# A change to a kernel

A Trainium2 kernel in raw Bass. Each change is traced through the code before it is run; then its result is given, and at the end why.

## The inputs

From the reference program:

~~~python
D_MODEL = 1024
BATCH = 1
SEQ = 512
DEPTH = 2
DEC_BATCH = 8
DEC_SEQ = 4
PAST_LEN = 256
PAGE_SIZE = 128
N_A = DEPTH // 2
N_B = DEPTH - N_A
RWKV_HEAD = 64
RWKV_H = D_MODEL // RWKV_HEAD
LORA_DECAY = 64
LORA_A = 64
LORA_V = 32
LORA_G = 160
GN_EPS = 64e-5
N_HEADS = 16
HEAD_DIM = 64
N_KV = 4
GROUP = N_HEADS // N_KV
CMP_STRIDE = 16
CMP_LEN = 2 * CMP_STRIDE
CMP_HID = 2 * HEAD_DIM
SEL_BLOCK = 64
N_SEL = 16
WINDOW = 512
Q_BLOCK = 64
QROW_BUDGET = 256
D_FF = 2816
RMS_EPS = 1e-6
NEG_INF = -1e30
FORCED_SCORE = 1e4
kernel_name = 'yoco_rwkv7_nsa_macaron_step'
RWKV_PARAMS = ('rw_mu', 'rw_w_rkv', 'rw_w0', 'rw_w1', 'rw_w2', 'rw_a0', 'rw_a1', 'rw_a2',
               'rw_g1', 'rw_g2', 'rw_k_k', 'rw_k_a', 'rw_r_k', 'rw_lnx_w', 'rw_lnx_b', 'rw_w_o')
~~~

The reference program's inputs, by name, type and shape:

~~~text
x_prompt: float32 [1, 512, 1024]
x_sample: float32 [8, 4, 1024]
cache_cs: float32 [20, 128, 4, 4, 64]
cache_win: float32 [8, 256, 2, 4, 64]
state_shift: float32 [1, 8, 1024]
state_wkv: float32 [1, 8, 16, 64, 64]
page_table: int32 [8, 2]
norm_g: float32 [2, 3, 1024]
ffn_w_in: float32 [2, 2, 1024, 5632]
ffn_w_out: float32 [2, 2, 2816, 1024]
rw_mu: float32 [1, 6, 1024]
rw_w_rkv: float32 [1, 3, 1024, 1024]
rw_w0: float32 [1, 1024]
rw_w1: float32 [1, 1024, 64]
rw_w2: float32 [1, 64, 1024]
rw_a0: float32 [1, 1024]
rw_a1: float32 [1, 1024, 64]
rw_a2: float32 [1, 64, 1024]
rw_g1: float32 [1, 1024, 160]
rw_g2: float32 [1, 160, 1024]
rw_k_k: float32 [1, 1024]
rw_k_a: float32 [1, 1024]
rw_r_k: float32 [1, 16, 64]
rw_lnx_w: float32 [1, 1024]
rw_lnx_b: float32 [1, 1024]
rw_w_o: float32 [1, 1024, 1024]
rw_v0: float32 [0, 1024]
rw_v1: float32 [0, 1024, 32]
rw_v2: float32 [0, 32, 1024]
kv_norm_g: float32 [1024]
kv_w: float32 [1024, 1536]
cmp_pos: float32 [2, 32, 64]
cmp_w1: float32 [2, 2048, 128]
cmp_w2: float32 [2, 128, 64]
b_w_in: float32 [1, 1024, 1072]
b_w_o: float32 [1, 1024, 1024]
final_g: float32 [1024]
~~~

## The kernel

This version passes the check below. Parts that the changes do not touch are left out, as marked.

~~~python
import math
from contextlib import ExitStack
import numpy as np
import concourse.bass as bass
from concourse import mybir
F32 = mybir.dt.float32
F32R = mybir.dt.float32r
I32 = mybir.dt.int32
ALU = mybir.AluOpType
ACT = mybir.ActivationFunctionType
AX = mybir.AxisListType.X
P = 128
D = 1024
DT = D // P
SEQ, DEC_B, DEC_T = 512, 8, 4
TOK = SEQ + DEC_B * DEC_T
# ... lines 17 to 21 left out
OUT_BUF = D
NH, HD, NKV = 16, 64, 4
PAST, PAGE = 256, 128
NPG = PAST // PAGE
CH = 64
# ... lines 27 to 51 left out
S_A, S_R, S_B, S_K, S_V, S_XR, S_XK = (i * SLOT for i in (1, 2, 3, 4, 5, 6, 7))
# ... lines 53 to 57 left out
CHB = S_XR
# ... lines 59 to 73 left out
SBUF = ATT
# ... lines 75 to 86 left out
    return tuple(x for n, c in enumerate("ABCD")
                 for x in ((f"in{c}{f}", FT_IN[n] // 2, True), (f"out{c}{f}", DT // 2, True)))
# ... lines 89 to 102 left out
C_ID, C_ONE, C_BLK, C_HSEL, C_RESET = 0, 128, 256, 384, 512
C_MP = C_RESET + TOK
C_MD = C_MP + 9 * 64
C_I = C_MD + 5 * 32
# ... lines 107 to 110 left out
NPAR = 22
C_ALL = C_PAR + NPAR * 8
M_STRICT, M_INCL, M_LOW, M_UP = 0, 1, 2, 3
# ... lines 114 to 120 stand in the diff
def turns_to(S):
    return sum(3 if x % 4 < 2 else 5 for x in range(S))
SLOPES = [float(np.exp2(np.float32(-8.0 * (h + 1) / NH))) for h in range(NH)]
def constants():
# ... lines 125 to 127 left out
    same = (np.arange(P)[:, None] // HD) == (np.arange(P)[None, :] // HD)
    c[:, C_BLK:C_BLK + P] = same
    hs = np.zeros((P, DT, NH), np.float32)
    for ft in range(DT):
# ... lines 132 to 141 left out
    for n, m in enumerate(mp):
        c[:, C_MP + n * CH:C_MP + (n + 1) * CH] = np.tile(m, (2, 1))
# ... lines 144 to 149 left out
    c[:, C_I:C_I + CH] = np.tile(np.eye(CH), (2, 1))
# ... lines 151 to 176 left out
    rows = np.zeros((P, 10), np.float32)
# ... lines 178 to 185 left out
        self.engine, self.sem, self.n = engine, sem, 0
# ... lines 187 to 192 left out
def program(nc, I, O):
    with ExitStack() as ctx:
        def sb(name, shape, dt=F32):
            return ctx.enter_context(nc.sbuf_tensor(name, shape, dt))
        def sem(name):
            return ctx.enter_context(nc.semaphore(name))
# ... lines 199 to 214 left out
        const = sb("const", [P, C_ALL])
        sg = sb("sg", [P, 2, TOK])
        wc = sb("wc", [P, DT, 16])
        st = sb("st", [P, DT, HD])
# ... lines 219 to 225 left out
        pst = ctx.enter_context(nc.psum_tensor("banks", [P, 8, 512], F32))
        def ar(off, *shape, p0=0, p1=P):
            n = 1
            for x in shape:
                n *= x
            v = arena[p0:p1, off:off + n]
            if len(shape) == 2:
                v = v.rearrange("p (a b) -> p a b", a=shape[0])
            elif len(shape) == 3:
                v = v.rearrange("p (a b c) -> p a b c", a=shape[0], b=shape[1])
            elif len(shape) == 4:
                v = v.rearrange("p (a b c d) -> p a b c d", a=shape[0], b=shape[1], c=shape[2])
            return v
# ... lines 239 to 267 left out
        ident = const[:, C_ID:C_ID + P]
# ... lines 269 to 281 left out
        t_a, t_r, t_b, t_k, t_v = (ar(x, DT, TOK) for x in (S_A, S_R, S_B, S_K, S_V))
# ... lines 283 to 288 left out
        expand = ar(G2 + 1024, D, p0=32, p1=48)
        bc = ar(BC, TOK, p0=32, p1=48)
        gn_rows = ar(S_K, TOK, p0=32, p1=48)
        shifts = ar(BC + TOK, DT, 9)
        tmp = [ar(LORA + n * TOK, TOK) for n in range(8)]
        EP, EN, EX, KR0, KK_, SQ, KP, RR0 = tmp
# ... lines 295 to 300 stand in the diff
        kslc, kwin = ar(KEYS, 2, TOK), ar(KEYS + 2 * TOK, 2, TOK)
        kvT = ar(KV, 12, TOK)
        cmpT = ar(CMPT, 4, 2, CMPTOK)
        cw1 = ar(CW1, 2, 16, P)
        chid = ar(CHID, 4, 2, 160)
        cpos, cw2, cred = ar(CSMALL, 2, 16), ar(CSMALL + 32, 2, HD), ar(CSMALL + 160, 2, P)
# ... lines 307 to 348 left out
        oh_done, o_split, keys_kept, eps_set = sem("oh_done"), sem("o_split"), sem("keys_kept"), sem("eps_set")
        x_in = [sem("x0_in"), sem("x1_in"), sem("x2_in"), sem("x3_in")]
# ... lines 351 to 372 stand in the diff
            sem("rows_in"), sem("kv_out"), sem("cache_cmp_in"), sem("cw_in"), sem("cprod"), sem("cred_done"))
        cmp_mm, cmp_ev, win_out = sem("cmp_mm"), sem("cmp_ev"), sem("win_out")
# ... lines 375 to 391 left out
        def _(sp):
# ... lines 393 to 399 left out
            def stream_split(name, src, c0=0, after=None, free=None):
                k0, n, ks = STAGES[name]
                cols = cols_of(name)
# ... lines 403 to 445 left out
        def _(pe):
# ... lines 447 to 620 left out
            def fill(b):
                if fills[b]:
                    pe.wait_ge(emptied[b], fills[b])
                fills[b] += 1
                return pst[:, 2 * b:2 * b + 2, :]
            def got(b):
                pe.wait_ge(emptied[b], fills[b])
# ... lines 628 to 695 left out
            def cols(h, q, c):
                o = (h % 2) * 512 + (h // 2) * 64
                return slice(64 * q, 64 * q + c), slice(o, o + c)
            def wide(ap):
# ... lines 700 to 708 stand in the diff
            def gram(b, lhs, rhs, u, c, nq):
                buf = wide(fill(b))
                for h0 in range(0, NH, 2):
                    for h, q in tiles_in_turn(h0, nq):
                        t0 = u * P + 64 * q
                        f = slice(64 * (h % 2), 64 * (h % 2) + 64)
                        r, co = cols(h, q, c)
                        last = mm(buf[r, co], lhs[f, h // 2, t0:t0 + c], rhs[f, h // 2, t0:t0 + c],
                                  start=True, stop=True)
                last.then_inc(filled[b], 1)
            def product(b, lhs, rhs, c, nq, signal=False, second=lambda: None):
                buf = wide(fill(b))
                for p in range(2):
                    if p:
                        second()
                    for h in range(p, NH, 2):
                        for q in range(nq):
                            r, co = cols(h, q, c)
                            last = mm(buf[r, co], lhs[r, co], rhs[r, co], start=True, stop=True)
                    if signal and p == 0:
                        last.then_inc(half_filled, 1)
# ... lines 730 to 737 stand in the diff
                gram(3, t_b, t_a, u, c, nq)
                gram(0, t_a, t_b, u, c, nq)
                gram(1, t_k, t_a, u, c, nq)
# ... lines 741 to 825 stand in the diff
                        r, co = cols(h, 0, 32)
                        o = (h % 2) * 512 + (h // 2) * 64
                        last = mm(buf[r, o:o + 64], AKT[r, co], V_[r, h * 64:h * 64 + 64], start=True, stop=True)
                    last.then_inc(filled[3], 1)
                    buf = fill(1).rearrange("p k (f x t) -> p k f x t", f=DT, x=2)
                    for b in range(DEC_B):
                        t0 = SEQ + DEC_T * b
# ... lines 833 to 836 left out
                    last.then_inc(filled[1], 1)
# ... lines 838 to 844 left out
                    for h in range(NH):
                        r, co = cols(h, 0, 32)
# ... lines 847 to 851 left out
                    for h in range(NH):
                        r, co = cols(h, 0, 32)
# ... lines 854 to 1094 left out
        def _(act):
# ... lines 1096 to 1103 left out
                def pair(i, begun=False):
                    if not begun:
                        split(name, i, 1)
                    finish(i, 0)
                    split(name, i + 1, 0)
                    finish(i, 1)
# ... lines 1110 to 1294 left out
            seen = [0, 0, 0, 0]
            def empty(b):
                seen[b] += 1
                act.wait_ge(filled[b], seen[b])
                return pst[:, 2 * b:2 * b + 2, :]
            def skip(*bs):
                for b in bs:
                    seen[b] += 1
# ... lines 1303 to 1346 left out
            for m in range(DT):
# ... lines 1348 to 1361 left out
                act.activation(SQ, SQ, ACT.Sqrt).then_inc(kkroot_done, 1)
            act.wait_ge(bonus_mm, DT)
            act.activation(halves(bc), pst[32:48, 6:8, 0:HALF], ACT.Copy).then_inc(bonus_done, 1)
            act.wait_ge(temps_free, DT)
            def flat(ap):
                return ap.rearrange("p b c -> p (b c)")
            halves_in = [0]
            def copy_halves(dst, rows, c):
                halves_in[0] += 1
                act.wait_ge(half_filled, halves_in[0])
                rows = rows if isinstance(rows, slice) else slice(0, rows)
                for p in range(2):
                    if p:
                        empty(0)
# ... lines 1376 to 1404 stand in the diff
                        f = slice(64 * p, 64 * p + 64)
                        ins = act.activation(y0[f].rearrange("p f x t -> p (f x t)"), buf[f, p, :], ACT.Copy)
                    ins.then_inc(emptied[1], 1)
                    skip(0)
                    act.activation(UU[0:32], flat(empty(2)[0:32]), ACT.Copy).then_inc(emptied[2], 1)
# ... lines 1410 to 1412 left out
            for ft in range(DT):
                skip(ft % 2)
                act.wait_ge(emptied[ft % 2], seen[ft % 2])
                act.activation(t_a[:, ft, :], t_r[:, ft, :], ACT.Square).then_inc(gn_sq, 1)
            act.activation(halves(gn_rows), empty(0)[32:48, :, 0:HALF], ACT.Sqrt, bias=eps[32:48, 1:2],
                           scale=1.0 / HD).then_inc(emptied[0], 1)
# ... lines 1419 to 1463 left out
            for n in range(10):
                act.wait_ge(vt_mm, n + 1)
                b = n % 4
                if n < 8:
                    dst, m = (v_slc, v_win)[n // 4][:, n % 4, :], P
                else:
                    dst, m = v_new[:, n - 8, :], 32
# ... lines 1471 to 1550 left out
        def _(dve):
# ... lines 1552 to 1561 left out
                def pair(i, begun=False):
                    if not begun:
                        split(name, i, 1)
                    finish(i, 0)
                    split(name, i + 1, 0)
                    finish(i, 1)
# ... lines 1568 to 1789 left out
            def empty(b):
                seen[b] += 1
                dve.wait_ge(filled[b], seen[b])
                return pst[:, 2 * b:2 * b + 2, :]
            def skip(*bs):
                for b in bs:
                    seen[b] += 1
# ... lines 1797 to 1840 left out
            for m in range(DT):
# ... lines 1842 to 1872 left out
                dve.scalar_tensor_tensor(out=SQ, in0=RR, scalar=par(Q_RK, m), in1=KP,
                                         op0=ALU.mult, op1=ALU.mult).then_inc(rk_done, 1)
                own.wait()
                do(dve.tensor_tensor(t_b[:, m, :], KR, EN, ALU.mult))
                dve.tensor_tensor(t_k[:, m, :], KP, EN, ALU.mult).then_inc(temps_free, 1)
            dve.wait_ge(bonus_mm, DT)
            dve.wait_ge(temps_free, DT)
            def flat(ap):
# ... lines 1881 to 1892 stand in the diff
                def masked(dst, b, x, n=n, c=c):
                    return dve.tensor_tensor(by_head(dst[0:n], c), by_head(flat(empty(b)[0:n]), c), mask(x), ALU.mult)
                masked(ABT, 3, M_STRICT).then_inc(emptied[3], 1)
                do(masked(X_, 0, M_LOW))
                dve.wait_ge(emptied[3], seen[3])
                do(dve.tensor_tensor(by_head(XT[0:n], c), by_head(ABT[0:n], c), mask(M_UP), ALU.mult))
                own.wait()
                dve.tensor_tensor(by_head(X_[0:n], c), by_head(X_[0:n], c), eye, ALU.add).then_inc(emptied[0], 1)
                dve.tensor_tensor(by_head(XT[0:n], c), by_head(XT[0:n], c), eye, ALU.add).then_inc(xt_ready, 1)
                masked(AKT, 1, M_STRICT).then_inc(emptied[1], 1)
                masked(RBT, 2, M_INCL).then_inc(emptied[2], 1)
# ... lines 1904 to 1932 stand in the diff
                    buf = flat(empty(0)[0:32]).rearrange("p (f k i) -> p k f i", f=DT, k=2)
                    pp = PP[0:32].rearrange("p (k f i) -> p k f i", k=2, f=DT)
                    for k in range(2):
                        ins = dve.tensor_tensor(pp[:, k], pp[:, k], buf[:, k], ALU.add)
                    ins.then_inc(emptied[0], 1)
                    skip(2)
                    def build_v(ft):
                        if ft >= DT:
                            return
                        if ft >= 2:
                            dve.wait_ge(filled[2 + ft % 2], FILLS23[ft % 2] + ft // 2)
# ... lines 1944 to 1955 left out
                    for p in range(2):
                        f = slice(64 * p, 64 * p + 64)
                        src = buf[f, p, :].rearrange("p (f t) -> p f t", f=DT)[:, :, 0:32]
# ... lines 1959 to 2122 left out
            for u in range(4):
                s, x, bank = sample_buf[u], u % 2, 2 * (u % 2)
# ... lines 2125 to 2153 left out
            for x in range(2):
                for p in range(2):
                    f = slice(64 * p, 64 * p + 64)
                    src = pst[f, 4, :].rearrange("p (b x k g t) -> p x k g b t", b=DEC_B, x=2, k=2, g=4)[:, x, p]
                    dst = oT[f, 4 * x:4 * x + 4, SEQ:TOK].rearrange("p g (b t) -> p g b t", t=DEC_T)
# ... lines 2159 to 2172 left out
        def _(pool):
# ... lines 2174 to 2187 left out
            for dst, src in ((w_w1, "w1"), (w_a1, "a1"), (w_g1, "g1"), (w_w2, "w2"), (w_a2, "a2"),
                             (shift0, "shift0")):
                pool.dma_start(dst, I[src]).then_inc(lora_in, 16)
            pool.dma_start(ptab[:], I["page_table"]).then_inc(table_in, 16)
            pool.dma_start(cbias[:, 2:12], I["valid"]).then_inc(att_in, 16)
            pool.dma_start(O["s_wink"][:, :, :, 0:PAST - DEC_T], I["win_k"][:, :, :, DEC_T:PAST])\
                .then_inc(win_out, 16)
            pool.dma_start(O["s_winv"][:, 0:PAST - DEC_T, :], I["win_v"][:, DEC_T:PAST, :]).then_inc(win_out, 16)
            pool.wait_ge(part_split, 6 * eighths_before(1 * FT - 1) + 6)
            pool.dma_start(w_g2a, I["g2"][0:P]).then_inc(lora_in, 16)
            pool.dma_start(w_g2b, I["g2"][P:160]).then_inc(lora_in, 16)
# ... lines 2199 to 2218 stand in the diff
            seq = const[0:32, C_SEQ:C_SEQ + DEC_B].unsqueeze(2).to_broadcast([32, DEC_B, HD])
            for ft in range(DT):
                if ft >= 2:
                    pool.wait_ge(filled[2 + ft % 2], FILLS23[ft % 2] + ft // 2)
# ... lines 2223 to 2229 left out
            pool.dma_start(O["s_wkv"], s0T).then_inc(wkv_out, 16)
# ... lines 2231 to 2242 left out
            with pool.Fori(0, DEC_B * NPG) as i:
                page = pool.value_load(ptab[0:1, bass.ds(i, 1)], min_val=0, max_val=I["pages"].shape[0] - 1)
                src = I["pages_c"][bass.ds(page, 1)].rearrange("o p (a t) -> p (o a) t", a=8)
                for half in range(2):
                    dst = cmpT[64 * half:64 * half + 64].rearrange("p a b c -> p (a b) c")
# ... lines 2248 to 2329 left out
def kernel(**inputs):
# ... lines 2331 to 2335 left out
    cols = np.concatenate([np.arange(h * HD, h * HD + HD) for h in head_order])
    const, expand, att, valid = constants()
# ... lines 2338 to 2374 left out
    in_map, I, O = {}, {}, {}
# ... lines 2376 to 2378 left out
        I[name] = nc.dram_tensor(f"in_{name}", v.shape, mybir.dt.from_np(v.dtype), kind="ExternalInput").ap()
    I["scratch"] = nc.dram_tensor("scratch", (DEC_B * DEC_T, 48), F32, kind="Internal").ap()
    for name, shape in _OUTS.items():
        O[name] = nc.dram_tensor(f"out_{name}", shape, F32, kind="ExternalOutput").ap()
# ... lines 2383 to 2388 left out
    s_wkv = r["s_wkv"].reshape(2, HD, DT, DEC_B, HD).transpose(3, 2, 0, 4, 1).reshape(1, DEC_B, NH, HD, HD)
# ... lines 2390 to 2397 left out
~~~

## The check

Each version is built for the chip and then run in the instruction-level simulator with its race detector on. The run must end, and the outputs must be finite and agree with the reference within bounds. A version can fail by a data race, a semaphore race, a deadlock, NaN or inf, wrong values, a read of memory that it has not written, or a refusal by the build. The simulator fills memory that was never written with NaN and refuses most reads of bytes that still belong to an earlier tile.

## Change 1, to the kernel above

~~~diff
--- before.py
+++ after.py
@@ -114,7 +114,43 @@
 T_D0, T_DC, T_DH, T_DD = 0, 512, 640, 640 + 1280
 T_PT2 = T_DD + 1024
 LEVELS_P, LEVELS_D = (2, 4, 8, 16, 32), (2,)
-FILLS23 = (40, 19)
+FILLS23 = (4, 3)
+UNITS = SEQ // P
+def pair_fills():
+    table, count = {}, [0, 0, 0, 0]
+    def put(b, *key):
+        count[b] += 1
+        table[key] = (b, count[b])
+    for u in range(UNITS):
+        if u == 0:
+            put(1, "abt", 0)
+            put(0, "x", 0)
+            put(3, "xt", 0)
+        put(1, "v", u)
+        put(1, "ta", u)
+        put(2, "p0", u, 0, 0)
+        put(3, "b", u)
+        put(2, "p0", u, 0, 1)
+        for x in range(len(LEVELS_P) - 1):
+            for g in range(2):
+                put(0, "p1", u, x, g)
+                put(1, "p2", u, x, g)
+                put(2, "p0", u, x + 1, g)
+                if g == 0:
+                    put(3, ("k", "akt", "rbt", "rkt")[x], u)
+        put(0, "w0", u)
+        put(1, "p2", u, 4, 0)
+        put(2, "p2", u, 4, 1)
+        put(3, "state", u)
+        put(0, "y", u)
+        put(1, "mt", u)
+        put(2, "uu", u)
+        if u + 1 < UNITS:
+            put(1, "abt", u + 1)
+            put(1, "x", u + 1)
+            put(3, "xt", u + 1)
+    return table, tuple(count)
+PAIR_FILL, PAIR_LAST = pair_fills()
 def head_of(i, par):
     return (2 * (i // 4) + par) * 4 + i % 4
 PAIRS = DT * 4
@@ -295,6 +331,33 @@
         krs, rrs = (KR0, sg[:, 0, :]), (RR0, sg[:, 1, :])
         cb = [ar(CHB + n * 1024, 1024) for n in range(12)]
         V_, B_, K_, ABT, AKT, RBT, RKT, X_, XT, PP, AL, UU = cb
+        TA, W0, MT = UU, X_, PP
+        sts = [st, ar(CHB + 12 * 1024, DT, HD)]
+        def pair(*key):
+            b = PAIR_FILL[key][0]
+            return pst[:, 2 * b:2 * b + 2, :]
+        def filled_pair(engine, *key):
+            b, n = PAIR_FILL[key]
+            engine.wait_ge(pair_filled[b], n)
+        def emptied_pair(engine, *key):
+            b, n = PAIR_FILL[key]
+            engine.wait_ge(pair_emptied[b], 2 * n)
+        def two_banks(ap):
+            return ap.rearrange("p (k c) -> p k c", k=2)
+        def group(ap, g):
+            return ap[:, :, 256 * g:256 * g + 256]
+        def group_heads(ap, g):
+            return ap[:, :, 256 * g:256 * g + 256].rearrange("p k (a c) -> p k a c", c=HD)
+        def group_mask(x):
+            return const[:, C_MP + x * CH:C_MP + (x + 1) * CH].unsqueeze(1).unsqueeze(1).to_broadcast([P, 2, 4, CH])
+        def row_of(h, q):
+            r = (q + h) % 2
+            return slice(64 * r, 64 * r + 64)
+        def feat_of(h):
+            return slice(64 * (h % 2), 64 * (h % 2) + 64)
+        def col_of(h):
+            o = (h % 2) * 512 + (h // 2) * 64
+            return slice(o, o + 64)
         um = [ar(CHB + 7 * 1024, 2, 2, 512, p1=32), ar(CHB + 9 * 1024, 2, 2, 512, p1=32)]
         s0T = ar(S_B, DT, DEC_B, HD)
         y0 = ar(S_K, DT, 2, 32)
@@ -351,22 +414,26 @@
         const_in, lora_in, params_in = sem("const_in"), sem("lora_in"), sem("params_in")
         sq_done, sum_done, root_done, xn_done = (
             sem("sq_done"), sem("sum_done"), sem("root_done"), sem("xn_done"))
-        xs_done, lora_mm, lora_act, lw_mm, lw_sig, lw_taken, cum_done = (
-            sem("xs_done"), sem("lora_mm"), sem("lora_act"), sem("lw_mm"), sem("lw_sig"), sem("lw_taken"),
+        xs_done, lora_mm, lora_act, lw_mm, lw_sig, cum_done = (
+            sem("xs_done"), sem("lora_mm"), sem("lora_act"), sem("lw_mm"), sem("lw_sig"),
             sem("cum_done"))
-        diff_done, exps_done, rk_copied, kksq_done, kksum_done, kkmax_done, kkroot_done, rk_done, bonus_mm = (
-            sem("diff_done"), sem("exps_done"), sem("rk_copied"), sem("kksq_done"), sem("kksum_done"),
+        diff_done, exps_done, kksq_done, kksum_done, kkmax_done, kkroot_done, rk_done, bonus_mm = (
+            sem("diff_done"), sem("exps_done"), sem("kksq_done"), sem("kksum_done"),
             sem("kkmax_done"), sem("kkroot_done"), sem("rk_done"), sem("bonus_mm"))
         temps_free, bonus_done, shifts_done, shift_out = (
             sem("temps_free"), sem("bonus_done"), sem("shifts_done"), sem("shift_out"))
         filled = [sem(f"buf{b}_filled") for b in range(4)]
         emptied = [sem(f"buf{b}_emptied") for b in range(4)]
         half_filled, half_copied = sem("even_heads_filled"), sem("even_heads_copied")
-        pe_order = sem("pe_order")
+        pair_filled = [sem(f"pair{b}_filled") for b in range(4)]
+        pair_emptied = [sem(f"pair{b}_emptied") for b in range(4)]
+        x_ready, uu_done, uu_copied, state_done, y_chunk_done = (
+            sem("x_ready"), sem("uu_done"), sem("uu_copied"), sem("state_done"), sem("y_chunk_done"))
+        y_begun = sem("y_begun")
         al_ready, xt_ready, st_ready = sem("al_ready"), sem("xt_ready"), sem("st_ready")
         s0_in, um_u_ready, um_v_ready, wkv_ready, wkv_out = (
             sem("s0_in"), sem("um_u_ready"), sem("um_v_ready"), sem("wkv_ready"), sem("wkv_out"))
-        dve_step, act_step, pool_step = sem("dve_step"), sem("act_step"), sem("pool_step")
+        dve_step, pool_step = sem("dve_step"), sem("pool_step")
         gn_sq, gn_inverse = sem("gn_sq"), sem("gn_inverse")
         expand_in, chid_zero = sem("expand_in"), sem("chid_zero")
         rows_in, kv_out, cache_cmp_in, cw_in, cprod, cred_done = (
@@ -700,9 +767,8 @@
                 return ap.rearrange("p b c -> p (b c)")
             def turn(src, u, b):
                 buf = wide(fill(b))
-                n = P if u < 4 else 32
                 for ft in range(DT):
-                    last = pe.transpose(buf[0:n, ft * P:(ft + 1) * P], src[:, ft, u * P:u * P + n], ident)
+                    last = pe.transpose(buf[0:32, ft * P:(ft + 1) * P], src[:, ft, u * P:u * P + 32], ident)
                 last.then_inc(filled[b], 1)
             def tiles_in_turn(h0, nq):
                 return [(h0, 0), (h0 + 1, 1), (h0 + 1, 0), (h0, 1)] if nq == 2 else [(h0, 0), (h0 + 1, 0)]
@@ -730,8 +796,179 @@
                         halves_out[0] += 1
                 last.then_inc(filled[b], 1)
             halves_out = [0]
-            for u in range(5):
-                c, nq, levels = (64, 2, LEVELS_P) if u < 4 else (32, 1, LEVELS_D)
+            def into(*key):
+                bank, n = PAIR_FILL[key]
+                if n > 1:
+                    pe.wait_ge(pair_emptied[bank], 2 * (n - 1))
+                return wide(pair(*key))
+            def out_of(key, ins):
+                ins.then_inc(pair_filled[PAIR_FILL[key][0]], 1)
+            def feature_to_row(h):
+                return (h, 0), (h + 1, 0), (h + 1, 1), (h, 1)
+            def feature_to_half(h):
+                return (h, 0), (h + 1, 1), (h + 1, 0), (h, 1)
+            def half_to_row(h):
+                return (h, 0), (h, 1), (h + 1, 1), (h + 1, 0)
+            def row_to_half(h):
+                return (h, 0), (h, 1), (h + 1, 0), (h + 1, 1)
+            def row_to_row(h):
+                return (h, 0), (h, 1), (h + 1, 1), (h + 1, 0)
+            def row_to_feature(h):
+                return (h, 0), (h + 1, 0), (h, 1), (h + 1, 1)
+            def half_of(q):
+                return slice(64 * q, 64 * q + 64)
+            def turned_rows(name, src, u):
+                buf = into(name, u)
+                for h0 in range(0, NH, 2):
+                    for h, q in feature_to_row(h0):
+                        t0, f = u * P + 64 * q, feat_of(h)
+                        last = mm(buf[row_of(h, q), col_of(h)], src[f, h // 2, t0:t0 + 64], ident[f, f],
+                                  start=True, stop=True)
+                out_of((name, u), last)
+            def gram_rows(name, lhs, rhs, u, by_half=False):
+                buf = into(name, u)
+                for h0 in range(0, NH, 2):
+                    for h, q in (feature_to_half if by_half else feature_to_row)(h0):
+                        t0, f = u * P + 64 * q, feat_of(h)
+                        r = half_of(q) if by_half else row_of(h, q)
+                        last = mm(buf[r, col_of(h)], lhs[f, h // 2, t0:t0 + 64], rhs[f, h // 2, t0:t0 + 64],
+                                  start=True, stop=True)
+                out_of((name, u), last)
+            def off_diagonal(u, x, g):
+                pe.wait_ge(al_ready, (5 * u + x) * 2 + g + 1)
+                if x:
+                    emptied_pair(pe, "p1", u, x - 1, g)
+                else:
+                    pe.wait_ge(x_ready, u + 1)
+                buf = into("p0", u, x, g)
+                for h0 in range(8 * g, 8 * g + 8, 2):
+                    for h, q in half_to_row(h0):
+                        r, co = half_of(q), col_of(h)
+                        last = mm(buf[row_of(h, q), co], AL[r, co], X_[r, co], start=True, stop=True)
+                out_of(("p0", u, x, g), last)
+            def inverse_rows(u, x, g):
+                emptied_pair(pe, "p0", u, x, g)
+                if x:
+                    emptied_pair(pe, "p2", u, x - 1, g)
+                else:
+                    pe.wait_ge(xt_ready, u + 1)
+                buf = into("p1", u, x, g)
+                for h0 in range(8 * g, 8 * g + 8, 2):
+                    for h, q in row_to_half(h0):
+                        r, co = row_of(h, q), col_of(h)
+                        last = mm(buf[half_of(q), co], XT[r, co], PP[r, co], start=True, stop=True)
+                out_of(("p1", u, x, g), last)
+            def inverse_columns(u, x, g):
+                emptied_pair(pe, "p0", u, x, g)
+                if x:
+                    emptied_pair(pe, "p2", u, x - 1, g)
+                buf = into("p2", u, x, g)
+                for h0 in range(8 * g, 8 * g + 8, 2):
+                    for h, q in row_to_row(h0):
+                        r, co = row_of(h, q), col_of(h)
+                        last = mm(buf[r, co], PP[r, co], XT[r, co], start=True, stop=True)
+                out_of(("p2", u, x, g), last)
+            def both_chunks(name, u, parts, order, where):
+                buf = into(name, u)
+                for h0 in range(0, NH, 2):
+                    for h, q in order(h0):
+                        rows, cols_out, a, b = where(h, q)
+                        last = mm(buf[rows, cols_out], a, b, start=(h0 == 0), stop=parts == 1, skip_group_check=True)
+                out_of((name, u), last)
+            gram_rows("abt", t_b, t_a, 0, True)
+            gram_rows("x", t_a, t_b, 0, True)
+            gram_rows("xt", t_b, t_a, 0)
+            for u in range(UNITS):
+                turned_rows("v", t_v, u)
+                turned_rows("ta", t_a, u)
+                off_diagonal(u, 0, 0)
+                turned_rows("b", t_b, u)
+                off_diagonal(u, 0, 1)
+                for x in range(len(LEVELS_P) - 1):
+                    for g in range(2):
+                        inverse_rows(u, x, g)
+                        inverse_columns(u, x, g)
+                        off_diagonal(u, x + 1, g)
+                        if g == 0:
+                            if x == 0:
+                                turned_rows("k", t_k, u)
+                            elif x == 1:
+                                gram_rows("akt", t_k, t_a, u)
+                            elif x == 2:
+                                gram_rows("rbt", t_b, t_r, u)
+                            else:
+                                gram_rows("rkt", t_k, t_r, u)
+                emptied_pair(pe, "v", u)
+                emptied_pair(pe, "akt", u)
+                both_chunks("w0", u, 1, row_to_row, lambda h, q: (
+                    row_of(h, q), col_of(h), AKT[row_of(h, q), col_of(h)], V_[row_of(h, q), col_of(h)]))
+                inverse_columns(u, 4, 0)
+                inverse_columns(u, 4, 1)
+                def by_chunk(h, q):
+                    return slice(512 * q + (h // 2) * 64, 512 * q + (h // 2) * 64 + 64)
+                emptied_pair(pe, "k", u)
+                both_chunks("state", u, 2, row_to_feature, lambda h, q: (
+                    feat_of(h), by_chunk(h, q), K_[row_of(h, q), col_of(h)], V_[row_of(h, q), col_of(h)]))
+                emptied_pair(pe, "rkt", u)
+                both_chunks("y", u, 3, row_to_feature, lambda h, q: (
+                    feat_of(h), by_chunk(h, q), V_[row_of(h, q), col_of(h)], RKT[row_of(h, q), col_of(h)]))
+                emptied_pair(pe, "ta", u)
+                emptied_pair(pe, "p2", u, 4, 0)
+                emptied_pair(pe, "p2", u, 4, 1)
+                both_chunks("mt", u, 1, row_to_feature, lambda h, q: (
+                    feat_of(h), by_chunk(h, q), TA[row_of(h, q), col_of(h)], XT[row_of(h, q), col_of(h)]))
+                emptied_pair(pe, "w0", u)
+                both_chunks("uu", u, 2, row_to_row, lambda h, q: (
+                    row_of(h, q), col_of(h), XT[row_of(h, q), col_of(h)], W0[row_of(h, q), col_of(h)]))
+                emptied_pair(pe, "mt", u)
+                uu_buf, state_buf, y_buf = (wide(pair(n, u)) for n in ("uu", "state", "y"))
+                for q in range(2):
+                    chunk = 2 * u + q
+                    now, t0 = sts[chunk % 2], u * P + 64 * q
+                    pe.wait_ge(st_ready, chunk + 1)
+                    for h in range(NH):
+                        last = mm(uu_buf[row_of(h, q), col_of(h)], MT[feat_of(h), by_chunk(h, q)],
+                                  now[feat_of(h), h // 2, :], start=False, stop=True, skip_group_check=True)
+                    last.then_inc(uu_done, 1)
+                    def from_state(final):
+                        for h in range(NH):
+                            ins = mm(y_buf[feat_of(h), by_chunk(h, q)], now[feat_of(h), h // 2, :],
+                                     t_r[feat_of(h), h // 2, t0:t0 + 64], start=False, stop=final, skip_group_check=True)
+                        return ins
+                    def from_rows(final):
+                        for h in range(NH):
+                            ins = mm(y_buf[feat_of(h), by_chunk(h, q)], UU[row_of(h, q), col_of(h)],
+                                     RBT[row_of(h, q), col_of(h)], start=False, stop=final, skip_group_check=True)
+                        return ins
+                    if q:
+                        from_state(False).then_inc(y_begun, 1)
+                    if u + 1 < UNITS:
+                        if q == 0:
+                            gram_rows("abt", t_b, t_a, u + 1, True)
+                        else:
+                            gram_rows("x", t_a, t_b, u + 1, True)
+                    emptied_pair(pe, "b", u)
+                    if q == 0:
+                        pe.wait_ge(uu_copied, 2 * (u + 1))
+                    else:
+                        emptied_pair(pe, "uu", u)
+                    for h in range(NH):
+                        last = mm(state_buf[feat_of(h), by_chunk(h, q)], B_[row_of(h, q), col_of(h)],
+                                  UU[row_of(h, q), col_of(h)], start=False, stop=True, skip_group_check=True)
+                    last.then_inc(state_done, 1)
+                    emptied_pair(pe, "rbt", u)
+                    if q:
+                        pe.wait_ge(y_begun, u + 1)
+                        from_rows(True).then_inc(y_chunk_done, 1)
+                    else:
+                        from_rows(False)
+                        from_state(True).then_inc(y_chunk_done, 1)
+                if u + 1 < UNITS:
+                    gram_rows("xt", t_b, t_a, u + 1)
+            for b in range(4):
+                pe.wait_ge(pair_emptied[b], 2 * PAIR_LAST[b])
+            for u in (4,):
+                c, nq, levels = 32, 1, LEVELS_D
                 turn(t_v, u, 0)
                 turn(t_b, u, 1)
                 turn(t_k, u, 2)
@@ -741,85 +978,15 @@
                 gram(2, t_b, t_r, u, c, nq)
                 gram(3, t_k, t_r, u, c, nq)
                 got(0)
-                for n, _m in enumerate(levels):
-                    lev = u * 5 + n
-                    pe.wait_ge(al_ready, lev + 1)
-                    product(0, AL, X_, c, nq, signal=True)
-                    pe.wait_ge(xt_ready, u + 1)
-                    if n:
-                        got(2)
-                    pe.wait_ge(half_copied, halves_out[0])
-                    if n < len(levels) - 1:
-                        product(1, XT, PP, c, nq, second=lambda: got(0))
-                        product(2, PP, XT, c, nq)
-                    else:
-                        product(2, PP, XT, c, nq, second=lambda: got(0))
-                    if n < len(levels) - 1:
-                        got(1)
+                pe.wait_ge(al_ready, 2 * 5 * UNITS + 1)
+                product(0, AL, X_, c, nq, signal=True)
+                pe.wait_ge(xt_ready, u + 1)
+                pe.wait_ge(half_copied, halves_out[0])
+                product(2, PP, XT, c, nq, second=lambda: got(0))
                 got(1)
                 got(2)
                 got(3)
-                if u < 4:
-                    for q in range(2):
-                        t0 = u * P + 64 * q
-                        turns = 2 * u + q
-                        buf = wide(fill(3))
-                        for h in range(0, NH, 2):
-                            for p in range(2):
-                                r, co = cols(h + p, q, 64)
-                                last = mm(buf[r, co], AKT[r, co], V_[r, (h + p) * 64:(h + p) * 64 + 64],
-                                          start=(h == 0), stop=False, skip_group_check=True)
-                        last.then_inc(pe_order, 1)
-                        pe.wait_ge(pe_order, turns + 1)
-                        pe.wait_ge(st_ready, turns + 1)
-                        for p in range(2):
-                            f = slice(64 * p, 64 * p + 64)
-                            for h in range(p, NH, 2):
-                                r, co = cols(h, q, 64)
-                                last = mm(buf[r, co], t_a[f, h // 2, t0:t0 + 64], st[f, h // 2, :],
-                                          start=False, stop=True, skip_group_check=True)
-                        last.then_inc(filled[3], 1)
-                        ybuf = wide(fill(1))
-                        for h in range(0, NH, 2):
-                            for p in range(2):
-                                f = slice(64 * p, 64 * p + 64)
-                                o = p * 512 + (h // 2) * 64
-                                mm(ybuf[f, o:o + 64], st[f, h // 2, :], t_r[f, h // 2, t0:t0 + 64],
-                                   start=(h == 0), stop=False, skip_group_check=True)
-                        got(3)
-                        buf = wide(fill(0))
-                        for p in range(2):
-                            for h in range(p, NH, 2):
-                                r, co = cols(h, q, 64)
-                                last = mm(buf[r, co], XT[r, co], PP[r, co], start=True, stop=True)
-                            if p == 0:
-                                last.then_inc(half_filled, 1)
-                                halves_out[0] += 1
-                        last.then_inc(filled[0], 1)
-                        for p in range(2):
-                            if p:
-                                got(0)
-                            else:
-                                pe.wait_ge(half_copied, halves_out[0])
-                            for h in range(p, NH, 2):
-                                r, co = cols(h, q, 64)
-                                f = slice(64 * p, 64 * p + 64)
-                                o = p * 512 + (h // 2) * 64
-                                mm(ybuf[f, o:o + 64], UU[r, co], RBT[r, co],
-                                   start=False, stop=False, skip_group_check=True)
-                                last = mm(ybuf[f, o:o + 64], V_[r, h * 64:h * 64 + 64], RKT[r, co],
-                                          start=False, stop=True, skip_group_check=True)
-                        last.then_inc(filled[1], 1)
-                        buf = wide(fill(2))
-                        for h in range(NH):
-                            r, co = cols(h, q, 64)
-                            f = slice(64 * (h % 2), 64 * (h % 2) + 64)
-                            o = (h // 2) * 64
-                            mm(buf[f, o:o + 64], B_[r, h * 64:h * 64 + 64], UU[r, co], start=True, stop=False)
-                            last = mm(buf[f, o:o + 64], K_[r, h * 64:h * 64 + 64], V_[r, h * 64:h * 64 + 64],
-                                      start=False, stop=True)
-                        last.then_inc(filled[2], 1)
-                else:
+                if True:
                     pe.wait_ge(s0_in, 16)
                     buf = wide(fill(3))
                     for h in range(NH):
@@ -1376,29 +1543,45 @@
                     out = dst[:, 512 * p:512 * p + 512].rearrange("p (a c) -> p a c", a=NH // 2)[:, :, 0:c]
                     src = pst[rows, p, :].rearrange("p (a c) -> p a c", a=NH // 2)[:, :, 0:c]
                     act.activation(out, src, ACT.Copy).then_inc(emptied[0] if p else half_copied, 1)
-            for u in range(5):
-                n = P if u < 4 else 32
-                levels = LEVELS_P if u < 4 else LEVELS_D
+            def copy_pair(dst, *key):
+                filled_pair(act, *key)
+                act.activation(two_banks(dst), pair(*key), ACT.Copy).then_inc(pair_emptied[PAIR_FILL[key][0]], 2)
+            def copy_group(u, x, g):
+                filled_pair(act, "p0", u, x, g)
+                act.activation(group(two_banks(PP), g), group(pair("p0", u, x, g), g), ACT.Copy)\
+                   .then_inc(pair_emptied[2], 2)
+            for u in range(UNITS):
+                copy_pair(V_, "v", u)
+                copy_pair(TA, "ta", u)
+                copy_group(u, 0, 0)
+                copy_pair(B_, "b", u)
+                copy_group(u, 0, 1)
+                for x in range(1, len(LEVELS_P)):
+                    copy_group(u, x, 0)
+                    if x == 1:
+                        copy_pair(K_, "k", u)
+                    copy_group(u, x, 1)
+                copy_pair(W0, "w0", u)
+                filled_pair(act, "mt", u)
+                act.activation(two_banks(MT)[:, 0, :], pair("mt", u)[:, 0, :], ACT.Copy).then_inc(pair_emptied[1], 1)
+                for q in range(2):
+                    chunk, t0 = 2 * u + q, u * P + 64 * q
+                    act.wait_ge(uu_done, chunk + 1)
+                    even = row_of(0, q)
+                    act.activation(UU[even, 0:512], pair("uu", u)[even, 0, :], ACT.Copy)\
+                       .then_inc(pair_emptied[2] if q else uu_copied, 1)
+                    act.wait_ge(y_chunk_done, chunk + 1)
+                    act.activation(t_r[:, :, t0:t0 + 64], pair("y", u)[:, q, :].rearrange("p (f t) -> p f t", f=DT),
+                                   ACT.Copy).then_inc(pair_emptied[0], 1)
+            for u in (4,):
+                n = 32
+                levels = LEVELS_D
                 for b, dst in ((0, V_), (1, B_), (2, K_)):
                     act.activation(dst[0:n], flat(empty(b)[0:n]), ACT.Copy).then_inc(emptied[b], 1)
                 skip(3, 0, 1, 2, 3)
-                for x in range(len(levels)):
-                    copy_halves(PP[0:n], n, 64 if u < 4 else 32)
-                    skip(*((1, 2) if x < len(levels) - 1 else (2,)))
-                if u < 4:
-                    for q in range(2):
-                        r = slice(64 * q, 64 * q + 64)
-                        act.activation(PP[r], flat(empty(3)[r]), ACT.Copy).then_inc(emptied[3], 1)
-                        copy_halves(UU[r], r, 64)
-                        t0 = u * P + 64 * q
-                        buf = empty(1)
-                        for p in range(2):
-                            f = slice(64 * p, 64 * p + 64)
-                            ins = act.activation(t_r[f, :, t0:t0 + 64],
-                                                 buf[f, p, :].rearrange("p (f t) -> p f t", f=DT), ACT.Copy)
-                        ins.then_inc(emptied[1], 1)
-                        skip(2)
-                else:
+                copy_halves(PP[0:n], n, 32)
+                skip(2)
+                if True:
                     act.activation(PP[0:32], flat(empty(3)[0:32]), ACT.Copy).then_inc(emptied[3], 1)
                     buf = empty(1)
                     for p in range(2):
@@ -1881,12 +2064,77 @@
                 return ap.rearrange("p b c -> p (b c)")
             def by_head(ap, c):
                 return ap.rearrange("p (a c) -> p a c", a=NH)[:, :, 0:c]
-            st_ready_n = [1]
+            eye64 = const[:, C_I:C_I + CH].unsqueeze(1).to_broadcast([P, NH, CH])
+            def heads64(ap):
+                return ap.rearrange("p (a c) -> p a c", c=CH)
+            def mask64(x):
+                return const[:, C_MP + x * CH:C_MP + (x + 1) * CH].unsqueeze(1).to_broadcast([P, NH, CH])
+            def masked_pair(dst, x, *key):
+                filled_pair(dve, *key)
+                dve.tensor_tensor(heads64(dst), heads64(flat(pair(*key))), mask64(x), ALU.mult)\
+                   .then_inc(pair_emptied[PAIR_FILL[key][0]], 2)
+            def masked_halves(dst, x, *key):
+                filled_pair(dve, *key)
+                for k in range(2):
+                    dve.tensor_tensor(heads64(dst[:, 512 * k:512 * k + 512]), heads64(pair(*key)[:, k, :]),
+                                      mask64(x)[:, 0:DT, :], ALU.mult).then_inc(pair_emptied[PAIR_FILL[key][0]], 1)
+            def first_inverse(dst, x, ready, *key):
+                masked_pair(dst, x, *key)
+                emptied_pair(dve, *key)
+                dve.tensor_tensor(heads64(dst), heads64(dst), eye64, ALU.add).then_inc(ready, 1)
+            def add_group(dst, p, u, x, g):
+                filled_pair(dve, p, u, x, g)
+                if x:
+                    emptied_pair(dve, p, u, x - 1, g)
+                else:
+                    dve.wait_ge(x_ready if p == "p1" else xt_ready, u + 1)
+                half = group(two_banks(dst), g)
+                dve.tensor_tensor(half, half, group(pair(p, u, x, g), g), ALU.add)\
+                   .then_inc(pair_emptied[PAIR_FILL[p, u, x, g][0]], 2)
             dve.memset(st[:], 0.0).then_inc(st_ready, 1)
-            for u in range(5):
-                c, n, levels = (64, P, LEVELS_P) if u < 4 else (32, 32, LEVELS_D)
+            masked_pair(ABT, M_STRICT, "abt", 0)
+            first_inverse(X_, M_LOW, x_ready, "x", 0)
+            first_inverse(XT, M_UP, xt_ready, "xt", 0)
+            for u in range(UNITS):
+                for x in range(len(LEVELS_P) - 1):
+                    for g in range(2):
+                        add_group(X_, "p1", u, x, g)
+                        add_group(XT, "p2", u, x, g)
+                    if x == 1:
+                        masked_halves(AKT, M_STRICT, "akt", u)
+                    elif x == 2:
+                        masked_halves(RBT, M_INCL, "rbt", u)
+                    elif x == 3:
+                        masked_halves(RKT, M_INCL, "rkt", u)
+                add_group(XT, "p2", u, 4, 0)
+                add_group(XT, "p2", u, 4, 1)
+                filled_pair(dve, "mt", u)
+                dve.tensor_copy(two_banks(MT)[:, 1, :], pair("mt", u)[:, 1, :]).then_inc(pair_emptied[1], 1)
+                for q in range(2):
+                    chunk = 2 * u + q
+                    now, then = sts[chunk % 2], sts[(chunk + 1) % 2]
+                    odd = row_of(1, q)
+                    dve.wait_ge(uu_done, chunk + 1)
+                    dve.tensor_copy(UU[odd, 512:1024], pair("uu", u)[odd, 1, :])\
+                       .then_inc(pair_emptied[2] if q else uu_copied, 1)
+                    if u + 1 < UNITS:
+                        if q == 0:
+                            masked_pair(ABT, M_STRICT, "abt", u + 1)
+                        else:
+                            first_inverse(X_, M_LOW, x_ready, "x", u + 1)
+                    dve.wait_ge(state_done, chunk + 1)
+                    dve.wait_ge(st_ready, chunk + 1)
+                    buf = pair("state", u)[:, q, :].rearrange("p (f i) -> p f i", f=DT)
+                    dve.tensor_tensor(then[:], now[:], buf, ALU.add).then_inc(pair_emptied[3], 1)
+                    dve.wait_ge(pair_emptied[3], 2 * (PAIR_FILL["state", u][1] - 1) + q + 1)
+                    w = wc[:, :, chunk:chunk + 1].to_broadcast([P, DT, HD])
+                    dve.tensor_tensor(then[:], then[:], w, ALU.mult).then_inc(st_ready, 1)
+                if u + 1 < UNITS:
+                    first_inverse(XT, M_UP, xt_ready, "xt", u + 1)
+            for u in (4,):
+                c, n, levels = 32, 32, LEVELS_D
                 def mask(x, n=n, c=c, u=u):
-                    o = (C_MP if u < 4 else C_MD) + x * c
+                    o = C_MD + x * c
                     return const[0:n, o:o + c].unsqueeze(1).to_broadcast([n, NH, c])
                 eye = const[0:n, C_I:C_I + c].unsqueeze(1).to_broadcast([n, NH, c])
                 skip(0, 1, 2)
@@ -1904,29 +2152,11 @@
                 masked(RKT, 3, M_INCL).then_inc(emptied[3], 1)
                 dve.wait_ge(emptied[0], seen[0])
                 dve.wait_ge(xt_ready, u + 1)
-                for x in range(len(levels)):
-                    skip(0)
-                    if x < len(levels) - 1:
-                        buf = by_head(flat(empty(1)[0:n]), c)
-                        dve.tensor_tensor(by_head(X_[0:n], c), by_head(X_[0:n], c), buf, ALU.add)\
-                           .then_inc(emptied[1], 1)
-                    buf = by_head(flat(empty(2)[0:n]), c)
-                    dve.tensor_tensor(by_head(XT[0:n], c), by_head(XT[0:n], c), buf, ALU.add)\
-                       .then_inc(emptied[2], 1)
-                    if x < len(levels) - 1:
-                        dve.wait_ge(emptied[1], seen[1])
-                        dve.wait_ge(emptied[2], seen[2])
-                if u < 4:
-                    for q in range(2):
-                        skip(3, 1, 0)
-                        buf = flat(empty(2))[:, 0:512].rearrange("p (f i) -> p f i", f=DT)
-                        dve.wait_ge(st_ready, st_ready_n[0])
-                        dve.tensor_tensor(st[:], st[:], buf, ALU.add).then_inc(emptied[2], 1)
-                        dve.wait_ge(emptied[2], seen[2])
-                        w = wc[:, :, 2 * u + q:2 * u + q + 1].to_broadcast([P, DT, HD])
-                        dve.tensor_tensor(st[:], st[:], w, ALU.mult).then_inc(st_ready, 1)
-                        st_ready_n[0] += 1
-                else:
+                skip(0)
+                buf = by_head(flat(empty(2)[0:n]), c)
+                dve.tensor_tensor(by_head(XT[0:n], c), by_head(XT[0:n], c), buf, ALU.add)\
+                   .then_inc(emptied[2], 1)
+                if True:
                     skip(3)
                     dve.wait_ge(emptied[3], seen[3])
                     skip(1)
@@ -2199,20 +2429,22 @@
             pool.dma_start(expand, I["expand"]).then_inc(expand_in, 16)
             pool.wait_ge(shifts_done, 1)
             pool.dma_start(O["shifts"], shifts).then_inc(shift_out, 16)
-            for u in range(5):
-                c, n, levels = (64, P, LEVELS_P) if u < 4 else (32, 32, LEVELS_D)
-                if u == 4:
-                    pool.wait_ge(filled[3], 4 * u + 2)
-                    pool.dma_start(s0T, I["s_wkv"]).then_inc(s0_in, 16)
-                for x in range(len(levels)):
-                    pool.wait_ge(emptied[3], 4 * u + 1)
-                    if u or x:
-                        pool.wait_ge(filled[0], 9 * u + 2 + x if x else 9 * u - 2)
-                    o = (C_MP if u < 4 else C_MD) + (M_UP + 1 + x) * c
-                    m = const[0:n, o:o + c].unsqueeze(1).to_broadcast([n, NH, c])
-                    al = AL[0:n].rearrange("p (a c) -> p a c", a=NH)[:, :, 0:c]
-                    ab = ABT[0:n].rearrange("p (a c) -> p a c", a=NH)[:, :, 0:c]
-                    pool.tensor_tensor(al, ab, m, ALU.mult).then_inc(al_ready, 1)
+            for u in range(UNITS):
+                emptied_pair(pool, "abt", u)
+                for x in range(len(LEVELS_P)):
+                    for g in range(2):
+                        if x:
+                            filled_pair(pool, "p0", u, x - 1, g)
+                        pool.tensor_tensor(group_heads(two_banks(AL), g), group_heads(two_banks(ABT), g),
+                                           group_mask(M_UP + 1 + x), ALU.mult).then_inc(al_ready, 1)
+            pool.wait_ge(filled[3], 2)
+            pool.dma_start(s0T, I["s_wkv"]).then_inc(s0_in, 16)
+            pool.wait_ge(emptied[3], 1)
+            o = C_MD + (M_UP + 1) * 32
+            m = const[0:32, o:o + 32].unsqueeze(1).to_broadcast([32, NH, 32])
+            al = AL[0:32].rearrange("p (a c) -> p a c", a=NH)[:, :, 0:32]
+            ab = ABT[0:32].rearrange("p (a c) -> p a c", a=NH)[:, :, 0:32]
+            pool.tensor_tensor(al, ab, m, ALU.mult).then_inc(al_ready, 1)
             pool.wait_ge(st_ready, 9)
             pool.dma_start(O["p_wkv"], st[:]).then_inc(wkv_out, 16)
             pool.wait_ge(emptied[2], FILLS23[0])
~~~

### Trace

1. Hunks in order.
- Constants: `FILLS23 = (4, 3)`; `pair_fills()` numbers every fill of the four two-bank PSUM pairs.
- Buffers: `TA, W0, MT = UU, X_, PP`; second state `sts[1]` at `CHB + 12 * 1024`; row, half and feature index helpers.
- Semaphores: `pair_filled`, `pair_emptied`, `x_ready`, `uu_done`, `uu_copied`, `state_done`, `y_chunk_done`, `y_begun` added; `lw_taken`, `rk_copied`, `pe_order`, `act_step` dropped.
- PE: `turn` shrinks to 32 rows; units 0–3 rewritten; unit 4 keeps the old path.
- ACT, DVE, Pool: the matching copies, masks, adds and AL masks, in groups of eight heads.

2. Does the table number fills in PE issue order? Bank pair 1, u=0: abt 1, v 2, ta 3, p2 for x=0..3 and g=0,1 as 4–11, p2(4,0) 12, mt 13, abt(1) 14, x(1) 15. PE issues abt, v, ta, the eight p2, p2(4,0), mt, then abt(1) in q=0 and x(1) in q=1: equal. Pair 3: xt 1, b 2, k 3, akt 4, rbt 5, rkt 6, state 7, xt(1) 8; the PE order agrees. Pair 0: x 1, p1 2–9, w0 10, y 11. Pair 2: ten p0, p2(4,1) 11, uu 12. All match.

3. Does each fill receive exactly two empties? `copy_pair`, `copy_group`, `masked_pair` and `add_group` give 2; `masked_halves` gives 1+1. mt: ACT 1 and DVE 1. state: DVE once per q. y: ACT once per q. uu: `pair_emptied[2] if q else uu_copied`, so each engine gives one at q=1. `copy_group` hardcodes pair 2, and every p0 is on pair 2. p2(4,1) takes its semaphore from the table, also 2. The sums hold; no later fill can supply an early count, because `into` waits for 2(n-1).

4. Is there a cycle in u=0? PE x=0: p1(0,0) needs XT and the first PP copy; p2; p0(1,0) needs `al_ready` 3, which Pool gives after p0(0,0) is filled, and p1(0,0) emptied by DVE. Then k needs b emptied; ACT copies B_ before p0(0,1). Middle trip x=2: rbt needs akt emptied; DVE masks it after p2(1,1), already issued. At x=3, rkt needs rbt, masked after x=2. w0 waits v, akt and p1(3,1); y waits W0's copy; mt waits both last p2 adds. No back edge.

5. The chunk loop. q=0: PE waits `st_ready` 1 from the memset, writes uu, issues abt(u+1) after mt is emptied, and waits `uu_copied` 2. ACT and DVE copy upon `uu_done`; DVE masks abt next, then waits `state_done`. q=1: `st_ready` 2 follows the multiply; x(u+1) needs abt emptied, which preceded it in DVE. PE's wait for uu emptied is met because DVE copies UU before waiting for x. Last trip u=3: no next grams; `st_ready` ends at 9 as Pool expects, and chunk 7 writes `sts[0]`, which is `st`, the tile `p_wkv` stores.

6. Could two row tiles strike one bank and quadrant? The PSUM page of the Trainium skill says that this raises a collision. Gram: even heads use rows 0–63 and bank 0, odd heads rows 64–127 and bank 1. half_to_row: (0,0) goes K0 to quadrants 0–1 of bank 0, (0,1) K64 to 2–3 of bank 0, (1,1) K64 to 0–1 of bank 1, (1,0) K0 to 2–3 of bank 1; all distinct. row_to_half and row_to_feature are likewise one row tile per target.

7. Accumulating parts may change row tile. y at q=0: V/RKT, UU/RBT and state all map K0 to rows 0–63. At q=1 `from_state` uses K0 for even heads where `from_rows` uses K64, the same target. `pe.wait_ge(y_begun, u + 1)` separates them. The initial y uses K64 there too, but mt was issued after y and its emptied wait precedes the loop. For uu, q=0 keeps the initial row tile; q=1 changes it, after `uu_done` chunk 0 led to `st_ready`. Closed.

8. `has_written`: start is `h0 == 0`. In w0 and uu the four first matmuls hit rows 0/64 × banks 0/1 once each; in state, y and mt they hit feature halves × banks q. Later heads find cleared bits and overwrite; later parts at start=False add. That is the skill's accumulation rule.

9. Engine collisions: ACT reads mt bank 0 while DVE reads bank 1; uu likewise. ACT reads y bank 0 while PE writes y bank 1; DVE reads state bank 0, PE writes bank 1 only later. No shared bank.

10. Aliases. X_ is last read by off_diagonal(u,4,1), ahead of w0, whose fill gates ACT's W0 write. PP is last read by p2(4,1), ahead of mt. TA is read by mt; UU is written after `uu_done`, and the next TA after a later PE fill. PE completes matmuls in program order, as the TensorE page says. ABT(u+1) overwrites what Pool read: the last `al_ready` of u was awaited by PE before uu. `then` at a chunk was `now` a chunk earlier; its last PE reader precedes `state_done`.

11. DVE dependent pairs: `first_inverse` waits its own empties; `add_group` waits the previous level or `x_ready`/`xt_ready`; the state multiply waits 2(n-1)+q+1. Only one PSUM input per op, and Pool touches SBUF only.

12. Algebra: uu = XTᵀW0 + MTᵀS with MT = TAᵀXT, that is X(AKTᵀV + AS). The state sum before the decay multiply is the old one. XT masks the raw gram by M_UP instead of the M_STRICT product; the mask values are left out. The old X_ already used M_LOW on a raw gram, which suggests plain masks.

13. Unit 4: bank 2 is filled by turn, gram, product and UU, 4; bank 3 by two grams and one more, 3. `al_ready` needs 41 = 40 + 1. `xt_ready` 5 is four units plus this one. Pool's `filled[3]` 2 is the second gram, so t_b is fully read before s0T lands. PE waits all `PAIR_LAST` counts before reusing the banks.

14. Unseen: what occupies 512 words at `CHB + 12288`, whether dropped semaphores have hidden uses, and the scope of the inner `pair(i, begun)`. Its deeper indentation and its use of `name` suggest a nested function. Increments of 2 on compute instructions: the skill's quick reference speaks of 1; whether 2 is refused it does not say.

15. Weighing: counts, order, row tiles and aliases all close in the printed lines. The riskiest new access is `from_rows` after `from_state` at q=1, closed by the `y_begun` wait; next is the unseen placement of `sts[1]`. A pass is forecast; a race at that address would be the likeliest failure.

Verdict before the run: it passes the check (chance of passing: 79 in 100).

### Result

The version passed the check. It also gave the right result on a Trainium2 chip.

## Why change 1 passed

A near version failed with a data race:

~~~text
PsumBankConflict: PSUM bank conflict (core 0): PE WRITE(banks) and the earlier PE WRITE(banks) both use PSUM bank 1, partitions 0-31, and nothing orders them: the earlier instruction is PE instruction #4547 and engine PE is only synchronized with PE instructions through #4484. PSUM collision: two Tensor Engine matmuls from different row tiles (stationary operands at SBUF partitions 64 and 0, tiling mode 64x64) write the same PSUM bank quadrant (partitions 0-63 and 0-63) without ordering. The PE array runs different row tiles of one tiling mode concurrently; on trn2 this is NRT error 1004 (PSUM_COLLISION) at 4 or more fp32 columns per matmul and silently wrong sums at 1-2 columns.
[cut]
~~~

From that version to this one (the hunks that bear on the fault; one other is left out):

~~~diff
--- before.py
+++ after.py
@@ -930,4 +931,16 @@
                                   now[feat_of(h), h // 2, :], start=False, stop=True, skip_group_check=True)
                     last.then_inc(uu_done, 1)
+                    def from_state(final):
+                        for h in range(NH):
+                            ins = mm(y_buf[feat_of(h), by_chunk(h, q)], now[feat_of(h), h // 2, :],
+                                     t_r[feat_of(h), h // 2, t0:t0 + 64], start=False, stop=final, skip_group_check=True)
+                        return ins
+                    def from_rows(final):
+                        for h in range(NH):
+                            ins = mm(y_buf[feat_of(h), by_chunk(h, q)], UU[row_of(h, q), col_of(h)],
+                                     RBT[row_of(h, q), col_of(h)], start=False, stop=final, skip_group_check=True)
+                        return ins
+                    if q:
+                        from_state(False).then_inc(y_begun, 1)
                     if u + 1 < UNITS:
                         if q == 0:
@@ -945,11 +958,10 @@
                     last.then_inc(state_done, 1)
                     emptied_pair(pe, "rbt", u)
-                    for h in range(NH):
-                        mm(y_buf[feat_of(h), by_chunk(h, q)], UU[row_of(h, q), col_of(h)],
-                           RBT[row_of(h, q), col_of(h)], start=False, stop=False, skip_group_check=True)
-                    for h in range(NH):
-                        last = mm(y_buf[feat_of(h), by_chunk(h, q)], now[feat_of(h), h // 2, :],
-                                  t_r[feat_of(h), h // 2, t0:t0 + 64], start=False, stop=True, skip_group_check=True)
-                    last.then_inc(y_chunk_done, 1)
+                    if q:
+                        pe.wait_ge(y_begun, u + 1)
+                        from_rows(True).then_inc(y_chunk_done, 1)
+                    else:
+                        from_rows(False)
+                        from_state(True).then_inc(y_chunk_done, 1)
                 if u + 1 < UNITS:
                     gram_rows("xt", t_b, t_a, u + 1)
~~~

The weakest place is the `y` pair at `q=1`. Its target, bank 1 under `by_chunk(h, 1)`, is written from two row tiles. For even `h`, `from_state` takes `now[feat_of(h), ...]` at partitions 0–63. `from_rows` takes `UU[row_of(h, q), ...]` at 64–127, since `row_of` gives r = (1 + 0) % 2 = 1. Both write partitions 0–63.

The PSUM skill page states the deciding rule: different row tiles may not access one bank and quadrant at once, and software must order them. Here `from_state(False).then_inc(y_begun, 1)` comes first, and `pe.wait_ge(y_begun, u + 1)` stands before `from_rows(True)`.

The near version ran the UU/RBT loop and then the state loop with nothing between. Its message names bank 1, stationary operands at partitions 64 and 0, and targets 0-63 and 0-63. That fits an even head at `q=1`. The message gives no `u` or `h`, so the exact pair is likely rather than named.

At `q=0` both operands of an even head start at 0, so `from_rows(False)` followed by `from_state(True)` needs no wait. The opening V/RKT part at `q=1` also uses tile 64; `emptied_pair(pe, "mt", u)` waits on a fill issued after it, so it has finished before `from_state`.

The trace in hindsight. The forecast was right. Step 7 decided it: it found the K0 against K64 clash at `q=1` and closed it with the `y_begun` wait, exactly where the near version failed. Recounted: pair 1 reaches 15 at `x` of the next unit, pair 3 reaches 8, `y` is fill 11, `uu` fill 12, `al_ready` 41, `st_ready` 9, and `FILLS23` (4, 3).

Steps 12 and 14 rested on left-out lines: the mask values, the 512 words at `CHB + 12 * 1024`, and other uses of removed semaphores. The passing runs showed no fault from these, and semaphore increments of 2 were accepted. Step 12's mask reading was a guess that the correct values support.

To carry over. When a change accumulates several matmul parts into one PSUM bank, tabulate each part's stationary start partition against its target quadrant for every chunk parity. Where the row tile changes on one target within one tiling mode, look for a completion wait or an explicit drain between the parts, since issue order on PE does not order different row tiles of one tiling mode.
